# A change to a kernel

A Trainium2 kernel in raw Bass. Each change is traced through the code before it is run; then its result is given, and at the end why.

## The inputs

From the reference program:

~~~python
D_MODEL = 1024
BATCH = 1
SEQ = 1024
DEPTH = 1
D_LRU = 1024
LRU_HEADS = 16
LRU_BW = D_LRU // LRU_HEADS
RG_C = 8.0
CONV_K = 4
D_SSD = 1024
SSD_HEAD_DIM = 64
SSD_HEADS = D_SSD // SSD_HEAD_DIM
SSD_GROUPS = 4
SSD_STATE = 128
SSD_CHUNK = 128
SSD_CONV_DIM = D_SSD + 2 * SSD_GROUPS * SSD_STATE
D_MIX = D_LRU + D_SSD
IN_COLS = 2 * D_LRU + D_SSD + SSD_CONV_DIM + SSD_HEADS
MOE_GROUPS = 4
EXPERTS_PER_GROUP = 8
N_EXPERTS = MOE_GROUPS * EXPERTS_PER_GROUP
TOP_K = 2
D_EXPERT = 512
MOE_BLOCK = 128
EPS = 1e-6
kernel_name = "hybrid_rglru_ssd_hmoe_trunk"
~~~

The reference program's inputs, by name, type and shape:

~~~text
x: float32 [1, 1024, 1024]
norm_mix: float32 [1, 1024]
w_in: float32 [1, 1024, 5136]
lru_conv_w: float32 [1, 4, 1024]
lru_conv_b: float32 [1, 1024]
lru_wa: float32 [1, 16, 64, 64]
lru_ba: float32 [1, 16, 64]
lru_wx: float32 [1, 16, 64, 64]
lru_bx: float32 [1, 16, 64]
lru_lambda: float32 [1, 1024]
lru_norm: float32 [1, 1024]
ssd_conv_w: float32 [1, 4, 2048]
ssd_conv_b: float32 [1, 2048]
ssd_dt_bias: float32 [1, 16]
ssd_a_log: float32 [1, 16]
ssd_d: float32 [1, 16]
ssd_norm: float32 [1, 1024]
w_out: float32 [1, 2048, 1024]
norm_ffn: float32 [1, 1024]
w_coarse: float32 [1, 1024, 4]
b_coarse: float32 [1, 4]
w_fine: float32 [1, 4, 1024, 8]
b_fine: float32 [1, 4, 8]
w_gate: float32 [1, 32, 1024, 512]
w_up: float32 [1, 32, 1024, 512]
w_down: float32 [1, 32, 512, 1024]
final_norm: float32 [1024]
~~~

## The kernel

This version passes the check below. Parts that the changes do not touch are left out, as marked.

~~~python
from contextlib import ExitStack
import numpy as np
import concourse.bass as bass
from concourse import mybir
F32 = mybir.dt.float32
F32R = mybir.dt.float32r
I32 = mybir.dt.int32
ALU = mybir.AluOpType
ACT = mybir.ActivationFunctionType
AX_X = mybir.AxisListType.X
P = 128
D = 1024
SEQ = 1024
KT = D // P
TT = SEQ // P
NH = 16
HD = 64
NG = 4
CONV_K = 4
MG, EG = 4, 8
NE = MG * EG
DE = 512
EPS = 1e-6
DT_COL = 5 * D
GR = KT * P // 2
RAW, SPL = 5, 2
B_AT = 4
B_PER = 10
N_GR = B_AT + 8 * B_PER - 2
NR = MG + NE
MAX_OVER = 15
NBLK = NE + MAX_OVER + 1
CH = KT + DE // P
KD = DE // P
HL = 6
GU_AT, DN_AT = KT - CH, KT
DN_LAST = (NE - 1) * CH + KT
OVER_AT = NE * CH
PV_SIZES = dict(norm_mix=8, lru_cw=32, lru_cb=8, lru_ba=8, lru_bx=8, lam=8, lru_norm=8,
                ssd_norm=8, ssd_cw=64, ssd_cb=16, ssd_d=8)
PV = {}
for _n, _s in PV_SIZES.items():
    PV[_n] = sum(PV_SIZES[m] for m in list(PV_SIZES)[:list(PV_SIZES).index(_n)])
NPV = sum(PV_SIZES.values())
class Steps:
    def __init__(self, eng, sem):
        self.eng, self.sem, self.done, self.turn = eng, sem, 0, None
    def link(self, ins):
        ins.then_inc(self.sem, 1)
        self.done += 1
        self.eng.wait_ge(self.sem, self.done if self.turn is None else self.turn + self.done)
    def begin(self, i, per):
        self.turn, self.first, self.per = i * per, self.done, per
    def end(self, trips):
        assert self.done - self.first == self.per, (self.done - self.first, self.per)
        self.turn, self.done = None, self.first + trips * self.per
def link(eng, ins, sem, value):
    ins.then_inc(sem, 1)
    eng.wait_ge(sem, value)
def wait(eng, sem, value):
    if not (isinstance(value, int) and value <= 0):
        eng.wait_ge(sem, value)
def turns(eng, first, count, body, st=None, per=0):
    body(first)
    with eng.Fori(first + 1, first + count - 1) as i:
        if st:
            st.begin(i - (first + 1), per)
        body(i)
    if st:
        st.end(count - 2)
    body(first + count - 1)
def build(nc, a):
    with ExitStack() as ctx:
        def sb(name, shape, dt=F32):
            return ctx.enter_context(nc.sbuf_tensor(name, shape, dt))
        def sem(name):
            return ctx.enter_context(nc.semaphore(name))
        def dram(name, shape):
            return nc.dram_tensor(name, shape, F32).ap()
# ... lines 80 to 82 left out
        ps = ctx.enter_context(nc.psum_tensor("ps", [P, 8, 512], F32))
        def pair(b):
            return ps[:, b:b + 2, :].rearrange("p b n -> p (b n)")
# ... lines 86 to 90 left out
        stat = sb("stat", [P, 8, 16])
# ... lines 92 to 101 left out
        def hold(stack, name, shape, dt=F32):
            return stack.enter_context(nc.sbuf_tensor(name, shape, dt))
        XBC = hold(mixer, "XBC", [P, 16, SEQ])
        HR = hold(mixer, "HR", [P, KT, SEQ])
        def area_of(tile):
            def area(at, *dims):
                n = int(np.prod(dims))
                assert at + n <= tile.shape[1], (at, dims)
                t = tile[:, at:at + n]
                if len(dims) == 2:
                    return t.rearrange("p (a b) -> p a b", b=dims[1])
                if len(dims) == 3:
                    return t.rearrange("p (a b c) -> p a b c", b=dims[1], c=dims[2])
                return t
            return area
        first = ExitStack()
        XH = hold(first, "XH", [P, KT, SEQ], F32R)
        XL = hold(first, "XL", [P, KT, SEQ], F32R)
        tmp = hold(first, "tmp", [P, 8448])
        GH = hold(first, "GH", [P, SPL, GR], F32R)
        GL = hold(first, "GL", [P, SPL, GR], F32R)
# ... lines 123 to 130 left out
        HF = [HR[:, 2 + k, :].rearrange("p (k n) -> p k n", n=P) for k in range(2)]
        junk = HR[:, 4, :]
        NS = TT * NH
# ... lines 134 to 136 left out
        VR, ACS, EA = HR[0:NH, 6, :], HR[0:NH, 7, :], XBC[0:NH, 15, :]
# ... lines 138 to 140 left out
        YLH = hold(second, "YLH", [P, KT, SEQ], F32R)
        c_lo = hold(second, "c_lo", [P, 8448 + 2 * SPL * GR])
        area = area_of(c_hi)
        XDT, XW, SQL = area(0, D), area(1024, D), area(2048, D)
        BT, SM = area(3072, NG, P), area(3584, NG, P)
        EAB, STATE, YT, SQ = area(4096, KT, P), area(5120, D), area(6144, D), area(7168, D)
        area = area_of(c_lo)
        ZC = [area(1024 * k, KT, P) for k in range(2)]
        L = [area(2048, NH, P), area(8448, NH, P)]
        ACCL, ACCS = area(4096, D), area(5120, D)
        XC = area(6144, 12, P)
        XR = [area(at, 512) for at in (0, 512, 1024, 1536, 4096, 4608, 5120, 5632)]
        H2 = [area(0, D), area(1024, D)]
        H2T = area(4096, KT, P)
        JUNK = area(5120, D)
# ... lines 156 to 159 left out
        YSL = hold(third, "YSL", [P, KT, SEQ], F32R)
        hold(third, "over_x2", [P, KT, SEQ])
        YLL = hold(third, "YLL", [P, KT, SEQ], F32R)
        YSH = hold(third, "YSH", [P, KT, SEQ], F32R)
        LW = hold(third, "LW", [P, 2, KT, 512], F32R)
        hold(third, "over_h2", [P, 2048])
        SW = hold(third, "SW", [P, 2, 2, 512], F32R)
# ... lines 167 to 171 left out
        X2 = sb("X2", [P, TT, D])
        ring_gu = sb("ring_gu", [P, KT, D])
        XB, YB, SGH = sb("XB", [P, D]), sb("YB", [P, D]), sb("SGH", [P, 2 * DE])
        SG, HID = SGH[:, 0:DE], SGH[:, DE:2 * DE]
        XTH, XTL = sb("XTH", [P, D], F32R), sb("XTL", [P, D], F32R)
        HTH, HTL = sb("HTH", [P, DE], F32R), sb("HTL", [P, DE], F32R)
# ... lines 178 to 184 left out
        WH, WL = parts[0::2], parts[1::2]
        wr = stay[:, 1536:1536 + KT * NR].rearrange("p (k n) -> p k n", n=NR)
        LG = stay[:, 1824:1824 + TT * NR].rearrange("p (t n) -> p t n", n=NR)
        nrow = stay[:, 2112:2112 + 2 * D + NR]
# ... lines 189 to 218 left out
        w_in3 = [sem(f"w_in{k}") for k in range(3)]
        w_hi, w_lo, w_used, pass_mm, last_mm, evac, x2_done = map(
            sem, ("w_hi", "w_lo", "w_used", "pass_mm", "last_mm", "evac", "x2_done"))
        ss_mm, devo = sem("ss_mm"), sem("devo")
        dev2, inv2, h2_ready = sem("dev2"), sem("inv2"), sem("h2_ready")
        h2_out = [sem("h2_out0"), sem("h2_out1")]
        ht2_mm, ht2_act, lg_mm, lg_done = map(sem, ("ht2_mm", "ht2_act", "lg_mm", "lg_done"))
        rt = late[:, :, :].rearrange("p a n -> p (a n)")
        at = [0]
        def route_tile(*dims):
            n = int(np.prod(dims))
            t = rt[:, at[0]:at[0] + n]
            at[0] += n
            if len(dims) == 2:
                return t.rearrange("p (a b) -> p a b", b=dims[1])
            if len(dims) == 3:
                return t.rearrange("p (a b c) -> p a b c", b=dims[1], c=dims[2])
            return t
# ... lines 237 to 248 left out
        r_ge = route_tile(16, NE)
        rt_arg, rt_exp, rk_in, rk_mm, ab_in, tab_mm, tab_ready = map(
            sem, ("rt_arg", "rt_exp", "rk_in", "rk_mm", "ab_in", "tab_mm", "tab_ready"))
        wch_in = [sem(f"wch_in{j}") for j in range(CH)]
        hi_made, lo_made, ch_used, xb_in, xb_mm, xt_hi, xt_lo, sg_act, hid_ready = map(
            sem, ("hi_made", "lo_made", "ch_used", "xb_in", "xb_mm", "xt_hi", "xt_lo", "sg_act",
                  "hid_ready"))
        hidt_mm, ht_hi, ht_lo, yb_act, y_out = map(
            sem, ("hidt_mm", "ht_hi", "ht_lo", "yb_act", "y_out"))
        YL = [(late if t < 3 else ring_gu)[:, 2 * (t % 3):2 * (t % 3) + 2, :]
              for t in range(TT - 2)]
        YL += [ring_dn[:, 0:2, :], ring_dn[:, 2:4, :]]
        FSQ = late[:, 6, :]
        x3_ready, dev3, o_ready, out_done = map(sem, ("x3_ready", "dev3", "o_ready", "out_done"))
        block = ctx.enter_context(nc.Block())
        def param(name, i, k=0):
            return pv[:, bass.ds(i + (PV[name] + k), 1)]
        @block.sync
        def _(sp):
            for t in range(TT):
                sp.dma_start(xall[:, t, :], a["x"][t]).then_inc(x_in[t], 16)
                if t == 1:
                    sp.dma_start(pv[:, :], a["pv"]).then_inc(const_in, 16)
                    sp.dma_start(ident[:, :], a["ident"]).then_inc(const_in, 16)
                    sp.dma_start(tri[:, :], a["tri"]).then_inc(const_in, 16)
            def granule(at, slot):
                sp.dma_start(raw[:, slot % RAW, :], a["win"][bass.ds(at, 1)].rearrange(
                    "a p n -> p (a n)")).then_inc(g_in[slot % RAW], 16)
            def blocks(i):
                sp.dma_start(wblk, a["wblk"][bass.ds(i, 1)].rearrange(
                    "a p g n -> p (a g) n")).then_inc(wblk_in, 16)
# ... lines 280 to 298 left out
            def chunk_loads(c, p):
                wait(sp, ts_mm, c)
                sp.dma_start(XC, XBC[:, 0:12, bass.ds(c * P, P)]).then_inc(xc_in, 16)
                if isinstance(c, int) and c == 0:
                    sp.wait_ge(lru_done, 8)
                elif isinstance(c, int) and c == 1:
                    sp.wait_ge(g_used, N_GR)
                wait(sp, y_mm, c - 1)
                sp.dma_start(L[p], acs_d[:, bass.ds(c * P, P)].partition_broadcast(P)
                             ).then_inc(l_in[p], 16)
            def two_chunks(i):
                for p in range(2):
                    chunk_loads(i * 2 + p, p)
# ... lines 312 to 314 left out
            def w_granule(n):
                sp.dma_start(wraw[:, n % 3, :], a["wout"][n]).then_inc(w_in3[n % 3], 16)
            def x_half(m):
                sp.dma_start(XR[m % 8], a["x"][m % 8][:, m // 8 * 512:(m // 8 + 1) * 512]
                             ).then_inc(x_in[m % 8], 16)
# ... lines 320 to 325 left out
            sp.dma_start(wr, a["wr"]).then_inc(late_in, 16)
            sp.dma_start(nrow, a["nrow"].partition_broadcast(P)).then_inc(late_in, 16)
            sp.wait_ge(ss_mm, 1)
            for m in range(4, 8):
# ... lines 330 to 346 left out
            def load(j, e):
                sp.dma_start(ring[j], a["moe"][bass.ds(e * CH + j, 1)].rearrange(
                    "a p n -> p (a n)")).then_inc(wch_in[j], 16)
# ... lines 350 to 362 left out
            sp.wait_ge(tab_ready, 1)
            n_over = sp.value_load(over_i[0:1, 15:16], min_val=0, max_val=MAX_OVER)
            with sp.Fori(0, MAX_OVER) as o:
                with sp.If(n_over > o):
                    e = sp.value_load(over_i[0:1, bass.ds(o, 1)], min_val=0, max_val=NE - 1)
                    for j in range(CH):
                        sp.wait_ge(lo_made, o * CH + (OVER_AT - CH + 1 + j))
                        load(j, e)
            sp.wait_ge(y_out, n_over * 16 + NE * 16)
            for t in range(TT):
                sp.dma_start(YL[t], y_d.rearrange("(k t p) d -> t p k d", p=P, k=2)[t]
                             ).then_inc(x_in[t], 16)
            sp.wait_ge(out_done, 16 * TT)
        @block.tensor
        def _(pe):
            def project(at, slot, bank):
                for q in range(2):
                    pe.wait_ge(g_lo, at + (q + 1))
                    w = (slot + q) % SPL
                    for k in range(KT // 2):
                        col = slice(k * P, (k + 1) * P)
                        kk = q * (KT // 2) + k
                        for n, (wp, x) in enumerate(((GH, XH), (GH, XL), (GL, XH))):
                            for h in range(2):
                                mm = pe.matmul(ps[:, bank + h, :], wp[:, w, col],
# ... lines 388 to 417 left out
            pe.wait_ge(sp_exp, 3)
            def turn(i):
                at = i * B_PER + B_AT
                wait(pe, gate_act, i * 2)
                project(at, 0, 4)
                wait(pe, g_act, i)
                project(at + 2, 0, 0)
                pe.wait_ge(u_ready, i + 1)
                pe.wait_ge(wblk_in, i * 16 + 16)
                if isinstance(i, int) and i == 0:
                    pe.wait_ge(sp_exp, 5)
                for g in range(2):
                    for h in range(2):
                        mm = pe.matmul(ps[:, 6 - 2 * g + h, :], wblk[:, g, :],
                                       HR[:, bass.ds(i, 1), h * 512:(h + 1) * 512].rearrange(
                                           "p a n -> p (a n)"), start=True, stop=True)
                    mm.then_inc(gt_mm, 1)
                pe.wait_ge(z_act, i + 1)
                project(at + 4, 0, 2)
                pe.wait_ge(cv_e, i + 1)
                project(at + 6, 0, 0)
                if not (isinstance(i, int) and i == 7):
                    pe.wait_ge(cv_o, i + 1)
                    project(at + 8, 0, 2)
# ... lines 442 to 483 left out
            LP = [None]
            def two_chunks(i):
                for p in range(2):
                    LP[0] = L[p]
                    chunk(i * 2 + p)
# ... lines 489 to 495 left out
            def product(n, t, bank, parts, w):
                cols = slice(t * P, (t + 1) * P)
                k = n % KT
                for m, (y, wp) in enumerate(((parts[0], w[0]), (parts[0], w[1]),
                                             (parts[1], w[0]))):
                    mm = pe.matmul(ps[:, bank, :], y[:, k, cols], wp,
                                   start=(k == 0 and m == 0), stop=(k == KT - 1 and m == 2))
                return mm
# ... lines 504 to 519 left out
            for n in range(2, 3 * KT):
# ... lines 521 to 529 left out
                if n % KT < KT - 1:
                    mm.then_inc(w_used, 1)
            def last_half(t, half):
                for k in range(half * KT // 2, (half + 1) * KT // 2):
                    if t == 0:
                        pe.wait_ge(w_lo, 3 * KT + k + 1)
                    mm = product(3 * KT + k, t, t % 2, (YSH, YSL),
                                 [LW[:, q, k, :] for q in range(2)])
                if half == 1:
                    mm.then_inc(last_mm, 1)
            def turn_h2(t):
                pe.wait_ge(h2_ready, t + 1)
                if t >= 1:
                    pe.wait_ge(ht2_act, t)
                for k in range(KT):
                    mm = pe.transpose(ps[:, 4 + k // 4, (k % 4) * P:(k % 4 + 1) * P],
                                      H2[t % 2][:, k * P:(k + 1) * P], ident[:, :])
                mm.then_inc(ht2_mm, 1)
            def route(t):
                pe.wait_ge(ht2_act, t + 1)
                if t >= 1:
                    pe.wait_ge(lg_done, t)
                for k in range(KT):
                    mm = pe.matmul(ps[:, 6, 0:NR], H2T[:, k, :], wr[:, k, :],
                                   start=(k == 0), stop=(k == KT - 1))
                mm.then_inc(lg_mm, 1)
# ... lines 556 to 581 left out
            def turn_rows(count):
                pe.wait_ge(xb_in, count * 16)
                for k in range(KT):
                    mm = pe.transpose(ps[:, 2 + k // 4, (k % 4) * P:(k % 4 + 1) * P],
                                      XB[:, k * P:(k + 1) * P], ident[:, :])
                mm.then_inc(xb_mm, 1)
            def split_product(bank, hi, lo, k, at, slot, last):
                pe.wait_ge(lo_made, at + 1)
                rows = slice(k * P, (k + 1) * P)
                for n, (x, w) in enumerate(((hi, WH), (hi, WL), (lo, WH))):
                    for h in range(2):
                        mm = pe.matmul(ps[:, bank + h, :], x[:, rows],
                                       w[slot % HL][:, h * 512:(h + 1) * 512],
                                       start=(k == 0 and n == 0), stop=(last and n == 2))
                mm.then_inc(ch_used, 1)
            def gate_up(b, at, slot):
                pe.wait_ge(xt_lo, b + 1)
                pe.wait_ge(hid_ready, b)
                for k in range(KT):
                    split_product(0, XTH, XTL, k, at + k, slot + k, k == KT - 1)
            def down(b, at, slot):
                pe.wait_ge(ht_lo, b + 1)
                pe.wait_ge(yb_act, b)
                for k in range(KD):
                    split_product(5, HTH, HTL, k, at + k, slot + k, k == KD - 1)
            def turn_hidden(b):
                pe.wait_ge(hid_ready, b + 1)
                for k in range(KD):
                    mm = pe.transpose(ps[:, 4, k * P:(k + 1) * P], HID[:, k * P:(k + 1) * P],
                                      ident[:, :])
                mm.then_inc(hidt_mm, 1)
# ... lines 613 to 630 left out
        def _(act):
# ... lines 632 to 640 left out
            def upper(t):
                act.wait_ge(hf_ready, 2 * t + 2)
                act.activation(XH[:, :, t * P:(t + 1) * P], HF[t % 2], ACT.Copy
                               ).then_inc(xh_ready, 1)
            for t in range(TT):
                if t >= 2:
                    act.wait_ge(xt_ready, t - 1)
                act.activation(xn[t % 2], xall[:, t, :], ACT.Copy,
                               scale=stat[:, 2, t:t + 1]).then_inc(xn_ready, 1)
                if t >= 1:
                    upper(t - 1)
# ... lines 652 to 669 left out
            def z_tile(i):
                link(act, act.activation(A2, pair(2), ACT.Silu), z_act, i + 1)
                act.dma_start(z_d.rearrange("(j p) n -> j p n", p=P)[bass.ds(i, 1)].rearrange(
                    "a p n -> p (a n)"), A2).then_inc(z_out, 16)
# ... lines 674 to 676 left out
            act.wait_ge(dt_ready, 1)
            def turn(i):
                used = i * B_PER + B_AT
                two = lambda q: XBC[:, :, :].rearrange("p (i q) n -> p i q n", q=2)[
                    :, bass.ds(i, 1), q, :].rearrange("p a n -> p (a n)")
                xbc = lambda q: XBC[:, bass.ds(i * 2 + q, 1), :].rearrange("p a n -> p (a n)")
                act.wait_ge(g_used, used + 2)
                link(act, act.activation(HR[:, bass.ds(i, 1), :].rearrange("p a n -> p (a n)"), pair(4), ACT.Identity, bias=param("lru_cb", i),
                                         scale=param("lru_cw", i, 24)), tap_u, i + 1)
                act.wait_ge(g_used, used + 4)
                link(act, act.activation(xbc(0), pair(0), ACT.Identity,
                                         bias=param("ssd_cb", i * 2),
                                         scale=param("ssd_cw", i * 2, 48)), tap_e, i + 1)
                act.wait_ge(cv_e, i + 1)
                link(act, act.activation(two(0), two(0), ACT.Silu), silu_e, i + 1)
                act.wait_ge(gt_mm, i * 2 + 1)
                link(act, act.activation(TR, pair(6), ACT.Tanh,
                                         bias=prep[:, 0, bass.ds(i, 1)], scale=0.5),
                     gate_act, i * 2 + 1)
                act.wait_ge(gt_mm, i * 2 + 2)
                link(act, act.activation(TI, pair(4), ACT.Tanh,
                                         bias=prep[:, 1, bass.ds(i, 1)], scale=0.5),
                     gate_act, i * 2 + 2)
                st.link(act.activation(AA, TR, ACT.Exp, bias=prep[:, 2, bass.ds(i, 1)],
                                       scale=prep[:, 2, bass.ds(i, 1)]))
                st.link(act.activation(TR, TR, ACT.Tanh, bias=prep[:, 3, bass.ds(i, 1)],
                                       scale=prep[:, 3, bass.ds(i, 1)]))
                act.wait_ge(z_out, i * 16 + 16)
                link(act, act.activation(A2, AA, ACT.Square), a2_act, i + 1)
                act.wait_ge(g_used, used + 6)
                link(act, act.activation(xbc(1), pair(2), ACT.Identity,
                                         bias=param("ssd_cb", i * 2, 1),
                                         scale=param("ssd_cw", i * 2, 49)), tap_o, i + 1)
                act.wait_ge(m2_ready, i + 1)
                link(act, act.activation(A2, A2, ACT.Sqrt, bias=eps[:, 1:2]), sq_act, i + 1)
                act.wait_ge(cv_o, i + 1)
                link(act, act.activation(two(1), two(1), ACT.Silu), silu_o, i + 1)
                act.wait_ge(g_used, used + 8)
                wait(act, lru_g, i)
                link(act, act.activation(G, pair(0), ACT.Gelu_apprx_tanh), g_act, i + 1)
                if not (isinstance(i, int) and i == 7):
                    act.wait_ge(g_used, used + 10)
                    act.wait_ge(lru_done, i + 1)
                    z_tile(i + 1)
# ... lines 721 to 723 left out
            def decay_exp(c, p):
                act.wait_ge(diff_ready, c + 1)
                link(act, act.activation(L[p], L[p], ACT.Relu, scale=-1.0), clamped, c + 1)
                link(act, act.activation(L[p], L[p], ACT.Exp, scale=-1.0), e_ready, c + 1)
            def chunk(c, p, last=False):
# ... lines 729 to 737 left out
                act.activation(YLH[:, bass.ds(c, 1), :].rearrange("p a n -> p (a n)"), y,
                               ACT.Copy).then_inc(ylh_act, 1)
                if not last:
                    decay_exp(c + 1, 1 - p)
# ... lines 742 to 747 left out
            def decay_loads(c, p):
                wait(act, yt_done, c)
                for q in range(2):
                    act.dma_start(EAB[HD * q:HD * (q + 1)], ea_d.rearrange(
                        "(j q) s -> q j s", q=2)[q][:, bass.ds(c * P, P)
                        ].partition_broadcast(HD)).then_inc(ea_in, 16)
                wait(act, comb, c - 1)
                act.dma_start(ZC[p], z_d.rearrange("(j p) n -> p j n", p=P)[
                    :, :, bass.ds(c * P, P)]).then_inc(zc_in[p], 16)
# ... lines 757 to 770 left out
            for k in range(KT):
                act.activation(YSH[:, k, :], XBC[:, k, :], ACT.Copy).then_inc(ysh_act, 1)
            for t in range(TT):
                act.wait_ge(x2_done, t + 1)
# ... lines 775 to 786 left out
            link(act, act.activation(r_exp, r_exp, ACT.Exp), rt_exp, 1)
            def to_hi(j, b, at, slot):
                act.wait_ge(wch_in[j], b * 16 + 16)
                if not (isinstance(at, int) and at < HL):
                    act.wait_ge(ch_used, at + (1 - HL))
                act.activation(WH[slot % HL], ring[j], ACT.Copy).then_inc(hi_made, 1)
            def gates(b, used):
                act.wait_ge(ch_used, used)
                if not (isinstance(b, int) and b == 0):
                    act.wait_ge(hid_ready, b)
                act.activation(SG, ps[:, 0, :], ACT.Silu).then_inc(sg_act, 1)
            def rows_hi(b):
                act.wait_ge(xb_mm, b + 1)
                act.activation(XTH[:, :], pair(2), ACT.Copy).then_inc(xt_hi, 1)
            def hidden_hi(b):
                act.wait_ge(hidt_mm, b + 1)
                act.activation(HTH[:, :], ps[:, 4, :], ACT.Copy).then_inc(ht_hi, 1)
            def rows_out(b, used):
                act.wait_ge(ch_used, used)
                act.wait_ge(y_out, b * 16)
                act.activation(YB[:, :], pair(5), ACT.Copy).then_inc(yb_act, 1)
            act.wait_ge(lg_mm, TT)
            for p in range(2):
                act.wait_ge(h2_out[p], 16 * TT // 2)
            for j in range(HL):
                to_hi(j, 0, j, j)
            rows_hi(0)
            for j in range(HL, KT):
                to_hi(j, 0, j, j)
            gates(0, KT)
            rows_hi(1)
            for j in range(KT // 2):
                to_hi(j, 1, CH + GU_AT + j, GU_AT + j)
            hidden_hi(0)
            def turn(b, last):
                for j in range(KT // 2, KT):
                    to_hi(j, b, b * CH + (GU_AT + j), GU_AT + j)
                for j in range(KT, CH):
                    to_hi(j, b - 1, b * CH + (DN_AT - CH + j), DN_AT - CH + j)
                gates(b, b * CH + (GU_AT + KT))
                rows_hi(b + 1)
                if not last:
                    for j in range(KT // 2):
                        to_hi(j, b + 1, b * CH + (CH + GU_AT + j), GU_AT + j)
                hidden_hi(b)
                rows_out(b - 1, b * CH + DN_AT)
            with act.Fori(1, NE - 1) as b:
                turn(b, False)
            turn(NE - 1, True)
            for j in range(KT, CH):
                to_hi(j, NE - 1, DN_LAST - KT + j, DN_LAST - KT + j)
            rows_out(NE - 1, DN_LAST + KD)
            n_over = act.value_load(over_i[0:1, 15:16], min_val=0, max_val=MAX_OVER)
            with act.Fori(0, MAX_OVER) as o:
                with act.If(n_over > o):
                    for j in range(KT):
                        to_hi(j, o + NE, o * CH + (OVER_AT + j), j)
                    gates(o + NE, o * CH + (OVER_AT + KT))
                    rows_hi(o + (NE + 1))
                    for j in range(KT, CH):
                        to_hi(j, o + NE, o * CH + (OVER_AT + j), j)
                    hidden_hi(o + NE)
                    rows_out(o + NE, o * CH + (OVER_AT + CH))
            for t in range(TT):
                act.wait_ge(x3_ready, t + 1)
                st.link(act.activation(FSQ, X2[:, t, :], ACT.Square,
                                       accum_out=stat[:, 4, t:t + 1]))
                if t % 4 == 3:
                    half = slice(t - 3, t + 1)
                    link(act, act.activation(stat[:, 5, half], stat[:, 4, half], ACT.Sqrt,
                                             bias=eps[:, 0:1], scale=1.0 / D), dev3, t // 4 + 1)
            for t in range(TT):
                act.wait_ge(o_ready, t + 1)
                act.dma_start(a["out"][t], X2[:, t, :]).then_inc(out_done, 16)
        @block.vector
        def _(dve):
            st = Steps(dve, dve_step)
            st.link(dve.memset(eps[:, 0:1], EPS))
            dve.memset(eps[:, 1:2], 1e-30).then_inc(par_done, 1)
            link(dve, dve.memset(ones[:, :], 1.0), ones_ready, 1)
            dve.wait_ge(dev_ready, 1)
            link(dve, dve.reciprocal(stat[:, 2, 0:TT], stat[:, 1, 0:TT]), inv_ready, 1)
            dve.wait_ge(const_in, 48)
            def lower(t):
                dve.wait_ge(xh_ready, t + 1)
                cols = slice(t * P, (t + 1) * P)
                dve.tensor_tensor(XL[:, :, cols], HF[t % 2], XH[:, :, cols].bitcast(F32),
                                  ALU.subtract).then_inc(xl_ready, 1)
# ... lines 875 to 887 left out
            def softplus_tail(v, e, s, s2, p, out):
                st.link(dve.tensor_scalar(s, e, 2.0, None, ALU.add))
                st.link(dve.reciprocal(s, s))
                st.link(dve.tensor_tensor(s, s, e, ALU.mult))
                st.link(dve.tensor_tensor(s2, s, s, ALU.mult))
                st.link(dve.tensor_scalar(p, s2, 1.0 / 15, None, ALU.mult))
                for n in (13, 11, 9, 7, 5, 3):
                    st.link(dve.scalar_tensor_tensor(p, p, 1.0 / n, s2, ALU.add, ALU.mult))
                st.link(dve.scalar_tensor_tensor(p, p, 1.0, s, ALU.add, ALU.mult))
                st.link(dve.tensor_scalar(p, p, 2.0, None, ALU.mult))
                st.link(dve.scalar_tensor_tensor(out, v, 0.0, p, ALU.max, ALU.add))
            cols = lambda name: pv[:, PV[name]:PV[name] + 8]
            st.link(dve.tensor_scalar(prep[:, 0, :], cols("lru_ba"), 0.5, None, ALU.mult))
            st.link(dve.tensor_scalar(prep[:, 1, :], cols("lru_bx"), 0.5, None, ALU.mult))
            lam = slice(NS, NS + KT)
            th = lambda t: t.rearrange("p (c h) -> p c h", h=NH)
            st.link(dve.tensor_scalar(sv["v"][:, lam], cols("lam"), -1.0, None, ALU.mult))
# ... lines 905 to 928 left out
            def taps(acc, bank, name, i, stride, last_sem, count, col=0):
                for back in (1, 2, 3):
                    w = param(name, i, stride * (3 - back) + col)
                    ins = dve.scalar_tensor_tensor(
                        acc(back), pair(bank)[:, 0:SEQ - back], w, acc(back),
                        ALU.mult, ALU.add)
                    if back < 3:
                        st.link(ins)
                    else:
                        link(dve, ins, last_sem, count)
            def turn(i):
                part = lambda t, j: lambda n: t[:, bass.ds(j, 1), n:].rearrange(
                    "p a n -> p (a n)")
                hr = part(HR, i)
                dve.wait_ge(tap_u, i + 1)
                taps(hr, 4, "lru_cw", i, 8, u_ready, i + 1)
                dve.wait_ge(tap_e, i + 1)
                taps(part(XBC, i * 2), 0, "ssd_cw", i * 2, 16, cv_e, i + 1)
                dve.wait_ge(a2_act, i + 1)
                link(dve, dve.scalar_tensor_tensor(A2, A2, 1.0, TR, ALU.add, ALU.mult),
                     m2_ready, i + 1)
                st.link(dve.scalar_tensor_tensor(TI, TI, 1.0, hr(0), ALU.add, ALU.mult))
                dve.wait_ge(tap_o, i + 1)
                taps(part(XBC, i * 2 + 1), 2, "ssd_cw", i * 2, 16, cv_o, i + 1, 1)
                dve.wait_ge(sq_act, i + 1)
                st.link(dve.scalar_tensor_tensor(TI, TI, 0.5, A2, ALU.mult, ALU.mult))
                link(dve, dve.tensor_tensor_scan(hr(0), AA, TI, 0.0, ALU.mult, ALU.add),
                     lru_done, i + 1)
                dve.wait_ge(g_act, i + 1)
                link(dve, dve.tensor_tensor(hr(0), hr(0), G, ALU.mult), lru_g, i + 1)
# ... lines 959 to 962 left out
            def squares(c):
                dve.wait_ge(sqs, c + 1)
                dve.tensor_reduce(ACCS[:, bass.ds(c * P, P)],
                                  SQ.rearrange("p (k n) -> p n k", n=P), AX_X, ALU.add
                                  ).then_inc(accs, 1)
            def chunk(c, p, turn):
                col = lambda q: colv[:, q, bass.ds(c, 1), :].rearrange(
                    "p a h -> p (a h)").unsqueeze(2).to_broadcast([P, NH, HD])
# ... lines 971 to 1002 left out
                st.link(dve.tensor_tensor(s3(YT), s3(YT), y, ALU.add))
                dve.wait_ge(zc_in[p], turn * 16 + 16)
                link(dve, dve.tensor_tensor(y, s3(YT), ZC[p], ALU.mult), comb, c + 1)
            chunk(0, 0, 0)
# ... lines 1007 to 1015 left out
            def logits(t):
                dve.wait_ge(lg_mm, t + 1)
                link(dve, dve.tensor_tensor(LG[:, t, :], ps[:, 6, 0:NR], nrow[:, 2 * D:],
                                            ALU.add), lg_done, t + 1)
# ... lines 1020 to 1058 left out
            def first_max(vals, w, mx, eq, pos, out):
                st.link(dve.tensor_reduce(mx, vals, AX_X, ALU.max))
                st.link(dve.tensor_tensor(eq, vals, b3(mx, w), ALU.is_equal))
                st.link(dve.tensor_tensor(pos, eq, falling[:, 0:w].unsqueeze(1)
                                          .to_broadcast([P, TT, w]), ALU.mult))
                st.link(dve.tensor_reduce(r_pm, pos, AX_X, ALU.max))
                st.link(dve.tensor_tensor(out, pos, b3(r_pm, w), ALU.is_equal))
# ... lines 1066 to 1089 left out
            def per_choice(table, out):
                for k in range(2):
                    st.link(dve.tensor_tensor(r_tmp, r_M[k], table, ALU.mult))
                    st.link(dve.tensor_reduce(out[:, k * TT:(k + 1) * TT], r_tmp, AX_X, ALU.add))
            def multiples(vals, op, out):
                st.link(dve.tensor_scalar(out, vals, float(P), None, op))
                for m in range(2, TT):
                    st.link(dve.scalar_tensor_tensor(out, vals, float(P * m), out, op, ALU.add))
# ... lines 1098 to 1108 left out
            st.link(dve.tensor_tensor(r_os, r_os, r_eid, ALU.subtract))
            st.link(dve.tensor_scalar(r_g, r_J, 0.0, None, ALU.is_gt))
            st.link(dve.scalar_tensor_tensor(r_os, r_os, NE - 1.0, r_g, ALU.add, ALU.mult))
            st.link(dve.tensor_tensor(r_blk, r_os, r_eid, ALU.add))
# ... lines 1113 to 1120 left out
            st.link(dve.scalar_tensor_tensor(r_w1, r_exp[:, TT * MG:], 1.0, r_gw, ALU.add,
                                             ALU.mult))
            st.link(dve.reciprocal(wts[:, 0, :], r_w1))
            st.link(dve.tensor_tensor(wts[:, 1, :], wts[:, 0, :], r_exp[:, TT * MG:], ALU.mult))
            st.link(dve.tensor_tensor(r_ge, iota[:, 0:16].unsqueeze(2).to_broadcast([P, 16, NE]),
                                      r_oinc.unsqueeze(1).to_broadcast([P, 16, NE]), ALU.is_ge))
            st.link(dve.tensor_reduce(over[:, :], r_ge, AX_X, ALU.add))
            st.link(dve.tensor_scalar(over[:, :], over[:, :], NE - 1.0, None, ALU.min))
            st.link(dve.tensor_copy(over[:, 15:16], r_oinc[:, NE - 1:NE]))
            st.link(dve.tensor_copy(over_i[:, :], over[:, :]))
            dve.wait_ge(tab_mm, 1)
            st.link(dve.tensor_scalar(tab_f[:, 1, :], ps[:, 7, 0:NBLK], 0.0, 8192.0,
                                      ALU.is_equal, ALU.mult))
            st.link(dve.scalar_tensor_tensor(tab_f[:, 0, :], ps[:, 7, 0:NBLK], -1.0,
                                             tab_f[:, 1, :], ALU.add, ALU.add))
            st.link(dve.tensor_scalar(tab_f[:, 1, :], tab_f[:, 0, :], float(SEQ), -float(SEQ),
                                      ALU.is_ge, ALU.mult))
            st.link(dve.tensor_tensor(tab_f[:, 1, :], tab_f[:, 1, :], tab_f[:, 0, :], ALU.add))
            link(dve, dve.tensor_copy(tab_i[:, :, :], tab_f[:, :, :]), tab_ready, 1)
            def normed_rows(half):
                at = slice(4 * half, 4 * half + 4)
                dve.wait_ge(dev3, half + 1)
                st.link(dve.reciprocal(stat[:, 6, at], stat[:, 5, at]))
                for t in range(4 * half, 4 * half + 4):
                    dve.scalar_tensor_tensor(X2[:, t, :], X2[:, t, :], stat[:, 6, t:t + 1],
                                             nrow[:, D:2 * D], ALU.mult, ALU.mult
                                             ).then_inc(o_ready, 1)
            def to_lo(j, at, slot):
                dve.wait_ge(hi_made, at + 1)
                dve.tensor_tensor(WL[slot % HL], ring[j], WH[slot % HL].bitcast(F32),
                                  ALU.subtract).then_inc(lo_made, 1)
            def hidden(b):
                dve.wait_ge(sg_act, b + 1)
                dve.tensor_tensor(HID, SG, ps[:, 1, :], ALU.mult).then_inc(hid_ready, 1)
            def rows_lo(b):
                dve.wait_ge(xt_hi, b + 1)
                dve.tensor_tensor(XTL[:, :], pair(2), XTH[:, :].bitcast(F32),
                                  ALU.subtract).then_inc(xt_lo, 1)
            def hidden_lo(b):
                dve.wait_ge(ht_hi, b + 1)
                dve.tensor_tensor(HTL[:, :], ps[:, 4, :], HTH[:, :].bitcast(F32),
                                  ALU.subtract).then_inc(ht_lo, 1)
            rows_lo(0)
            dve.wait_ge(lo_made, HL)
            for j in range(HL, KT):
                to_lo(j, j, j)
            hidden(0)
            rows_lo(1)
            for j in range(KT // 2):
                to_lo(j, CH + GU_AT + j, GU_AT + j)
            hidden_lo(0)
            def turn(b, last):
                for j in range(KT // 2, KT):
                    to_lo(j, b * CH + (GU_AT + j), GU_AT + j)
                for j in range(KT, CH):
                    to_lo(j, b * CH + (DN_AT - CH + j), DN_AT - CH + j)
                hidden(b)
                rows_lo(b + 1)
                if not last:
                    for j in range(KT // 2):
                        to_lo(j, b * CH + (CH + GU_AT + j), GU_AT + j)
                hidden_lo(b)
            with dve.Fori(1, NE - 1) as b:
                turn(b, False)
            turn(NE - 1, True)
            for j in range(KT, CH):
                to_lo(j, DN_LAST - KT + j, DN_LAST - KT + j)
            n_over = dve.value_load(over_i[0:1, 15:16], min_val=0, max_val=MAX_OVER)
            with dve.Fori(0, MAX_OVER) as o:
                with dve.If(n_over > o):
                    for j in range(KT):
                        to_lo(j, o * CH + (OVER_AT + j), j)
                    hidden(o + NE)
                    rows_lo(o + (NE + 1))
                    for j in range(KT, CH):
                        to_lo(j, o * CH + (OVER_AT + j), j)
                    hidden_lo(o + NE)
            for t in range(TT):
                dve.wait_ge(x_in[t], 16 * 4)
                for k in range(2):
                    ins = dve.scalar_tensor_tensor(X2[:, t, :], YL[t][:, k, :],
                                                   wts[:, k, t:t + 1], X2[:, t, :],
                                                   ALU.mult, ALU.add)
                    if k == 0:
                        st.link(ins)
                    else:
                        ins.then_inc(x3_ready, 1)
                if t == 5:
                    normed_rows(0)
            normed_rows(1)
        @block.gpsimd
        def _(pool):
            st = Steps(pool, pool_step)
            def split(at, slot, loads):
                r, w = slot % RAW, slot % SPL
                pool.wait_ge(g_in[r], loads * 16)
                wait(pool, g_used, at + (1 - SPL))
                link(pool, pool.tensor_tensor(GH[:, w, :], raw[:, r, :],
                                        ones[:, 0:1].to_broadcast([P, GR]), ALU.mult),
                     g_hi, at + 1)
                pool.tensor_tensor(GL[:, w, :], raw[:, r, :], GH[:, w, :].bitcast(F32),
                                   ALU.subtract).then_inc(g_lo, 1)
            pool.wait_ge(ones_ready, 1)
            for at in range(B_AT):
                split(at, at, at // RAW + 1)
            def turn(i, count=B_PER):
                for g in range(count):
                    split(i * B_PER + (B_AT + g), B_AT + g,
                          i * (B_PER // RAW) + ((B_AT + g) // RAW + 1))
            with pool.Fori(0, 7) as i:
                turn(i)
            turn(7, B_PER - 2)
            wide = lambda name: pv[:, PV[name]:PV[name] + KT].unsqueeze(2).to_broadcast(
                [P, KT, P])
            def decays(c, p, turn):
                pool.wait_ge(l_in[p], turn * 16 + 16)
                link(pool, pool.tensor_tensor(
                    L[p], L[p], colv[:, 0, bass.ds(c, 1), :].rearrange("p a h -> p (a h)")
                    .unsqueeze(2).to_broadcast([P, NH, P]), ALU.subtract), diff_ready, c + 1)
            chunk_y = lambda c: XBC[:, 0:KT, bass.ds(c * P, P)]
            def chunk(c, p, turn, last=False):
                pool.wait_ge(xc_in, c * 16 + 16)
                y = chunk_y(c)
                link(pool, pool.tensor_tensor(y, y, wide("ssd_d"), ALU.mult), xd_ready, c + 1)
                if not last:
                    decays(c + 1, 1 - p, turn + p)
                pool.wait_ge(sql, c + 1)
                link(pool, pool.tensor_tensor(ACCL, ACCL, SQL, ALU.add), accl, c + 1)
# ... lines 1249 to 1289 left out
            pool.wait_ge(last_mm, TT)
            for j in range(HL):
                pool.wait_ge(hi_made, j + 1)
                pool.tensor_tensor(WL[j], ring[j], WH[j].bitcast(F32), ALU.subtract
# ... lines 1294 to 1298 left out
            def gather(b):
                if not (isinstance(b, int) and b == 0):
                    pool.wait_ge(xb_mm, b)
                st.link(pool.tensor_copy(idx_g[:, :], tab_i[:, 1, bass.ds(b, 1)]))
                pool.tensor_tensor(pad[:, 0:1], one, one, ALU.mult)
                pool.indirect_dma_start(
                    out=XB[:, :], out_offset=None, in_=h2_d,
                    in_offset=bass.IndirectOffsetOnAxis(ap=idx_g[:, 0:1], axis=0),
                    bounds_check=SEQ - 1, oob_is_err=False).then_inc(xb_in, 16)
            def scatter(b):
                pool.wait_ge(yb_act, b + 1)
                pool.wait_ge(y_out, b * 16)
                st.link(pool.tensor_copy(idx_s[:, :], tab_i[:, 0, bass.ds(b, 1)]))
                pool.tensor_tensor(pad[:, 1:2], one, one, ALU.mult)
                pool.indirect_dma_start(
                    out=y_d, out_offset=bass.IndirectOffsetOnAxis(ap=idx_s[:, 0:1], axis=0),
                    in_=YB[:, :], in_offset=None, bounds_check=2 * SEQ - 1,
                    oob_is_err=False).then_inc(y_out, 16)
            st.link(pool.memset(XB[:, :], 0.0))
            gather(0)
            gather(1)
            with pool.Fori(1, NE) as b:
                st.begin(b - 1, 2)
                gather(b + 1)
                scatter(b - 1)
            st.end(NE - 1)
            scatter(NE - 1)
            n_over = pool.value_load(over_i[0:1, 15:16], min_val=0, max_val=MAX_OVER)
            with pool.Fori(0, MAX_OVER) as o:
                with pool.If(n_over > o):
                    st.begin(o, 2)
                    gather(o + (NE + 1))
                    scatter(o + NE)
            pool.wait_ge(y_out, n_over * 16 + NE * 16)
            pool.wait_ge(scr_out, 32)
def kernel(**inputs):
    import concourse.bacc as bacc
    from concourse.bass_utils import run_bass_kernel_spmd
    f = {k: np.asarray(v) for k, v in inputs.items()}
    rows = lambda v: v.reshape(-1, P).T
    w_in = f["w_in"][0]
    w_dt = np.concatenate([w_in[:, DT_COL:], np.zeros((D, P - NH), np.float32)], axis=1)
    tiles = np.concatenate([w_in[:, :DT_COL], w_dt], axis=1).reshape(2, KT // 2, P, -1, P)
    tiles = tiles.transpose(3, 0, 2, 1, 4).reshape(-1, 2, P, GR)
    lru, gate, z, xbc, dt = 0, 8, 16, 24, 40
    order = [dt, z]
    for i in range(8):
        order += [lru + i, xbc + 2 * i, xbc + 2 * i + 1, gate + i, z + i + 1]
    win = tiles[order[:-1]].reshape(N_GR, P, GR)
    wblk = np.zeros((KT, P, 2, P), np.float32)
    for g, name in enumerate(("lru_wa", "lru_wx")):
        for q in range(2):
            s = slice(HD * q, HD * (q + 1))
            wblk[:, s, g, s] = f[name][0].reshape(KT, 2, HD, HD)[:, q]
    pv = np.concatenate([
        rows(f["norm_mix"][0]), rows(f["lru_conv_w"][0]), rows(f["lru_conv_b"][0]),
        rows(f["lru_ba"][0].reshape(-1)), rows(f["lru_bx"][0].reshape(-1)),
        rows(f["lru_lambda"][0]), rows(f["lru_norm"][0]), rows(f["ssd_norm"][0]),
        rows(f["ssd_conv_w"][0]), rows(f["ssd_conv_b"][0]),
        rows(np.repeat(f["ssd_d"][0], HD))], axis=1)
    hpar = np.stack([f["ssd_dt_bias"][0], f["ssd_a_log"][0]])
    wout = f["w_out"][0].reshape(2, KT, P, 2, 512).transpose(0, 3, 1, 2, 4).reshape(-1, P, 512)
    fine = f["w_fine"][0].transpose(1, 0, 2).reshape(D, NE)
    wr = np.concatenate([f["w_coarse"][0], fine], axis=1).reshape(KT, P, NR).transpose(1, 0, 2)
    nrow = np.concatenate([f["norm_ffn"][0], f["final_norm"], f["b_coarse"][0],
                           f["b_fine"][0].reshape(-1)])
    gu = np.stack([f["w_gate"][0].reshape(NE, KT, P, DE), f["w_up"][0].reshape(NE, KT, P, DE)],
                  axis=3).reshape(NE, KT, P, 2 * DE)
    moe = np.concatenate([gu, f["w_down"][0].reshape(NE, DE // P, P, D)], axis=1)
    n = np.arange(P, dtype=np.float32)
    tok = np.arange(TT)[None, :] * P + np.arange(P)[:, None]
    cst = np.concatenate([
        np.broadcast_to(n, (P, P)), tok + 1, SEQ + tok + 1,
        np.broadcast_to(EG - np.arange(EG), (P, EG)), n[:, None] < n[None, :]],
        axis=1).astype(np.float32)
    tri = (n[None, :] >= n[:, None]).astype(np.float32)
    arrays = {
        "x": f["x"].reshape(TT, P, D), "win": win, "wblk": wblk, "pv": pv,
        "hpar": hpar, "wout": wout, "wr": wr, "nrow": nrow, "moe": moe.reshape(NE * CH, P, D),
        "cst": cst, "tri": tri, "ident": np.eye(P, dtype=np.float32)}
    nc = bacc.Bacc("TRN2", target_bir_lowering=False, num_devices=1)
    a, feeds = {}, {}
    for name, v in arrays.items():
        feeds["in_" + name] = np.ascontiguousarray(v)
        a[name] = nc.dram_tensor("in_" + name, v.shape, F32, kind="ExternalInput").ap()
    a["out"] = nc.dram_tensor("out_x", (TT, P, D), F32, kind="ExternalOutput").ap()
    build(nc, a)
    r = run_bass_kernel_spmd(nc, [feeds], core_ids=[0])
    return r.results[0]["out_x"].reshape(1, SEQ, D)
~~~

## The check

Each version is built for the chip and then run in the instruction-level simulator with its race detector on. The run must end, and the outputs must be finite and agree with the reference within bounds. A version can fail by a data race, a semaphore race, a deadlock, NaN or inf, wrong values, a read of memory that it has not written, or a refusal by the build. The simulator fills memory that was never written with NaN and refuses most reads of bytes that still belong to an earlier tile. The race detector takes semaphore waits and drains, with what follows from them, as order. Queue order serves between TensorE's matmuls and transposes, except in the row-tile case below; on another engine it does not order a compute instruction's write after an earlier compute instruction's read, whatever the distance. It also counts as data races, when nothing orders them, two engines on one PSUM bank and 32-partition quadrant, reads included; two matmuls from different row tiles of one tiling mode into one bank and quadrant; and two Pool instructions in which different Q7 cores both read or both write the same 16 partitions, the cores being counted from each operand's start partition. A wait on an engine's compute instruction covers its earlier compute instructions. Most reads of SBUF or PSUM bytes last written under another tensor's name are refused, padding included.

## Change 1, to the kernel above

~~~diff
--- before.py
+++ after.py
@@ -259,7 +259,8 @@
               for t in range(TT - 2)]
         YL += [ring_dn[:, 0:2, :], ring_dn[:, 2:4, :]]
         FSQ = late[:, 6, :]
-        x3_ready, dev3, o_ready, out_done = map(sem, ("x3_ready", "dev3", "o_ready", "out_done"))
+        x3_ready, dev3, inv3, scaled, o_early, o_ready, out_done = map(
+            sem, ("x3_ready", "dev3", "inv3", "scaled", "o_early", "o_ready", "out_done"))
         block = ctx.enter_context(nc.Block())
         def param(name, i, k=0):
             return pv[:, bass.ds(i + (PV[name] + k), 1)]
@@ -372,6 +373,12 @@
             for t in range(TT):
                 sp.dma_start(YL[t], y_d.rearrange("(k t p) d -> t p k d", p=P, k=2)[t]
                              ).then_inc(x_in[t], 16)
+            for t in range(TT):
+                if t < TT // 2:
+                    sp.wait_ge(o_early, t + 1)
+                else:
+                    sp.wait_ge(o_ready, t - TT // 2 + 1)
+                sp.dma_start(a["out"][t], X2[:, t, :]).then_inc(out_done, 16)
             sp.wait_ge(out_done, 16 * TT)
         @block.tensor
         def _(pe):
@@ -828,25 +835,28 @@
                 if not last:
                     for j in range(KT // 2):
                         to_hi(j, b + 1, b * CH + (CH + GU_AT + j), GU_AT + j)
+                else:
+                    for j in range(KT, CH):
+                        to_hi(j, b, DN_LAST - KT + j, DN_LAST - KT + j)
                 hidden_hi(b)
                 rows_out(b - 1, b * CH + DN_AT)
             with act.Fori(1, NE - 1) as b:
                 turn(b, False)
             turn(NE - 1, True)
-            for j in range(KT, CH):
-                to_hi(j, NE - 1, DN_LAST - KT + j, DN_LAST - KT + j)
-            rows_out(NE - 1, DN_LAST + KD)
             n_over = act.value_load(over_i[0:1, 15:16], min_val=0, max_val=MAX_OVER)
             with act.Fori(0, MAX_OVER) as o:
                 with act.If(n_over > o):
-                    for j in range(KT):
+                    for j in range(HL):
+                        to_hi(j, o + NE, o * CH + (OVER_AT + j), j)
+                    rows_out(o + (NE - 1), o * CH + OVER_AT)
+                    for j in range(HL, KT):
                         to_hi(j, o + NE, o * CH + (OVER_AT + j), j)
                     gates(o + NE, o * CH + (OVER_AT + KT))
                     rows_hi(o + (NE + 1))
                     for j in range(KT, CH):
                         to_hi(j, o + NE, o * CH + (OVER_AT + j), j)
                     hidden_hi(o + NE)
-                    rows_out(o + NE, o * CH + (OVER_AT + CH))
+            rows_out(n_over + (NE - 1), n_over * CH + OVER_AT)
             for t in range(TT):
                 act.wait_ge(x3_ready, t + 1)
                 st.link(act.activation(FSQ, X2[:, t, :], ACT.Square,
@@ -855,9 +865,11 @@
                     half = slice(t - 3, t + 1)
                     link(act, act.activation(stat[:, 5, half], stat[:, 4, half], ACT.Sqrt,
                                              bias=eps[:, 0:1], scale=1.0 / D), dev3, t // 4 + 1)
-            for t in range(TT):
-                act.wait_ge(o_ready, t + 1)
-                act.dma_start(a["out"][t], X2[:, t, :]).then_inc(out_done, 16)
+                if t == 3:
+                    act.wait_ge(inv3, 1)
+                if 3 <= t < 7:
+                    act.activation(X2[:, t - 3, :], X2[:, t - 3, :], ACT.Copy,
+                                   scale=stat[:, 6, t - 3:t - 2]).then_inc(scaled, 1)
         @block.vector
         def _(dve):
             st = Steps(dve, dve_step)
@@ -1137,14 +1149,6 @@
                                       ALU.is_ge, ALU.mult))
             st.link(dve.tensor_tensor(tab_f[:, 1, :], tab_f[:, 1, :], tab_f[:, 0, :], ALU.add))
             link(dve, dve.tensor_copy(tab_i[:, :, :], tab_f[:, :, :]), tab_ready, 1)
-            def normed_rows(half):
-                at = slice(4 * half, 4 * half + 4)
-                dve.wait_ge(dev3, half + 1)
-                st.link(dve.reciprocal(stat[:, 6, at], stat[:, 5, at]))
-                for t in range(4 * half, 4 * half + 4):
-                    dve.scalar_tensor_tensor(X2[:, t, :], X2[:, t, :], stat[:, 6, t:t + 1],
-                                             nrow[:, D:2 * D], ALU.mult, ALU.mult
-                                             ).then_inc(o_ready, 1)
             def to_lo(j, at, slot):
                 dve.wait_ge(hi_made, at + 1)
                 dve.tensor_tensor(WL[slot % HL], ring[j], WH[slot % HL].bitcast(F32),
@@ -1179,12 +1183,13 @@
                 if not last:
                     for j in range(KT // 2):
                         to_lo(j, b * CH + (CH + GU_AT + j), GU_AT + j)
+                else:
+                    for j in range(KT, CH):
+                        to_lo(j, DN_LAST - KT + j, DN_LAST - KT + j)
                 hidden_lo(b)
             with dve.Fori(1, NE - 1) as b:
                 turn(b, False)
             turn(NE - 1, True)
-            for j in range(KT, CH):
-                to_lo(j, DN_LAST - KT + j, DN_LAST - KT + j)
             n_over = dve.value_load(over_i[0:1, 15:16], min_val=0, max_val=MAX_OVER)
             with dve.Fori(0, MAX_OVER) as o:
                 with dve.If(n_over > o):
@@ -1205,9 +1210,15 @@
                         st.link(ins)
                     else:
                         ins.then_inc(x3_ready, 1)
-                if t == 5:
-                    normed_rows(0)
-            normed_rows(1)
+                if t == 3 or t == TT - 1:
+                    half = slice(t - 3, t + 1)
+                    dve.wait_ge(dev3, t // 4 + 1)
+                    link(dve, dve.reciprocal(stat[:, 6, half], stat[:, 5, half]), inv3,
+                         t // 4 + 1)
+            for t in range(TT // 2, TT):
+                dve.scalar_tensor_tensor(X2[:, t, :], X2[:, t, :], stat[:, 6, t:t + 1],
+                                         nrow[:, D:2 * D], ALU.mult, ALU.mult
+                                         ).then_inc(o_ready, 1)
         @block.gpsimd
         def _(pool):
             st = Steps(pool, pool_step)
@@ -1322,13 +1333,20 @@
                 gather(b + 1)
                 scatter(b - 1)
             st.end(NE - 1)
-            scatter(NE - 1)
             n_over = pool.value_load(over_i[0:1, 15:16], min_val=0, max_val=MAX_OVER)
+            links = st.done
             with pool.Fori(0, MAX_OVER) as o:
                 with pool.If(n_over > o):
                     st.begin(o, 2)
                     gather(o + (NE + 1))
-                    scatter(o + NE)
+                    scatter(o + (NE - 1))
+            st.turn, st.done = n_over * 2, links
+            scatter(n_over + (NE - 1))
+            st.turn = None
+            for t in range(TT // 2):
+                pool.wait_ge(scaled, t + 1)
+                pool.tensor_tensor(X2[:, t, :], X2[:, t, :], nrow[:, D:2 * D], ALU.mult
+                                   ).then_inc(o_early, 1)
             pool.wait_ge(y_out, n_over * 16 + NE * 16)
             pool.wait_ge(scr_out, 32)
 def kernel(**inputs):
~~~

### Trace

1. Hunks in order.
 - Semaphores: `inv3`, `scaled` and `o_early` are added beside `x3_ready`, `dev3`, `o_ready` and `out_done`.
 - Sync: the eight output DMAs of `X2[:, t, :]` move here, gated by `o_early` (t<4) and `o_ready` (t≥4).
 - Scalar, MoE: the last down chunks' `to_hi` go inside `turn(NE-1, True)`; `rows_out` trails one block through the overflow loop, with a last call after it (YB, banks 5 and 6, `yb_act`).
 - Scalar, tail: `inv3` wait, four in-place scales of X2 tiles 0..3, `scaled`; output DMAs removed.
 - Vector: `normed_rows` removed; last `to_lo` calls moved; reciprocals into `stat[:, 6]` with `inv3`; scaling of tiles 4..7.
 - Pool: the scatter trails by one, `st.turn`/`st.done` are set by hand, and four multiplies of X2 by `nrow` increment `o_early`.

2. Chunk numbers in the last turn. With b=31, CH=12, GU_AT=-4, the gate/up chunks are 368..375 and the down chunks of 30 are 376..379. The moved calls use `DN_LAST - KT + j`, DN_LAST=380, so 380..383, slots 2..5 mod 6. A middle turn, b=5, converts `b * CH + (CH + GU_AT + j)` = 68..71 at the same place, slots -4..-1, which are 2..5 mod 6. Position and slots therefore agree; only the ring tile differs (j=8..11, `wch_in[j]` at 31*16+16=512).

3. Can those `to_hi` calls starve `hidden_hi(31)`, which now follows them? `act.wait_ge(ch_used, at + (1 - HL))` asks 375..378. `gates(31, 376)` has already had 376; 377 and 378 come from k=0 and 1 of `down(30)`. That product needs `ht_lo` 31 (from `hidden_lo(30)`, a turn back) and `yb_act` 30 (from `rows_out(29)`, a turn back). Nothing there needs `hidden_hi(31)`. The tensor queue's own order of these helpers is left out; a middle turn asks the same relative counts before `hidden_hi`.

4. Vector's moved calls: `dve.wait_ge(hi_made, at + 1)` asks 381..384 after `rows_lo(32)` and before `hidden_lo(31)`. Scalar issues those conversions after `rows_hi(32)` and before `hidden_hi(31)`, so neither engine waits on the other's later work. The ring tiles 8..11 are free to reload once lo_made reaches 380, which precedes both. WL's reuse follows from `hi_made`, itself behind the `ch_used` wait.

5. Overflow loop, o=0. `to_hi` for j=0..5 has at=384..389 and asks `ch_used` 379..384; 384 is the end of `down(31)`, which waits `yb_act` 31 from `rows_out(30)`, issued in the last turn. Then `rows_out(31, 384)` asks `y_out` 496, given by `scatter(30)` in the Pool loop's trip b=31. For j=6 and 7 the waits are 385 and 386, from gate/up of block 32, whose first six chunks are already converted. No cycle.

6. o=1: j=5 has at=401 and asks `ch_used` 396, the end of `down(32)`; that waited `yb_act` 32, given by `rows_out(31)` in trip 0. `rows_out(32, 396)` asks `y_out` 512 from `scatter(31)` in Pool's trip 0. At the largest count, 15, the last call is `rows_out(46, 564)`, and the last down chunk is 14*12+384+11=563, giving 564. With n_over=0 the call is `rows_out(31, 384)`.

7. Does the later evacuation collide with a product in banks 5 and 6? `down(b)` waits `yb_act` b, so block 32 cannot write those banks before `rows_out(31)` completes. Meanwhile gate/up writes banks 0 and 1, `turn_rows` 2 and 3, and `turn_hidden` 4. The Trainium skill's PSUM page makes collisions a matter of bank and quadrant, and these banks are disjoint. YB's overwrite is held by `act.wait_ge(y_out, b * 16)`.

8. Pool's lag. Trip o runs `gather(o + 33)`, asking `xb_mm` o+33: 33 for o=0, reached by `turn_rows` in turn 31. `rows_hi(33)` then needs that gather, which comes before `scatter(o + 31)`. The scatter asks `yb_act` o+32, supplied early in Scalar's same trip. After the loop, `scatter(n_over + 31)` indexes at most column 46 of the 48 in `tab_i`. Total scatters are 31+n_over+1, so `y_out` reaches n_over*16+512, the value Sync awaits.

9. The hand-set link count. Let `links` = L after `st.end`. In trip o, two copies wait 2o+L+1 and 2o+L+2. After n trips the semaphore is L+2n; `st.turn, st.done = n_over * 2, links` makes the last copy wait 2n+L+1, exactly its own increment. The untraced trips skipped by `If` add nothing. The unlinked `pad` write of the previous scatter is covered by this copy's wait, since a wait on an engine's compute instruction covers its earlier compute instructions.

10. Tail, first half. Vector at t=3 has issued `x3_ready` 4 and waits `dev3` 1. Scalar squares tiles 0..3, links, writes `stat[:, 5, 0:4]` and gives `dev3` 1, then waits `inv3` 1. Vector's linked reciprocal writes `stat[:, 6, 0:4]` and gives it. No loop: Scalar's wait comes after the increment Vector needs. Scales run at t=3,4,5,6 for tiles 0,1,2,3, four increments of `scaled`. Each tile's Square is already waited by `st.link`, and Vector's write by `x3_ready`.

11. Pool multiply: `pool.wait_ge(scaled, t + 1)` orders Scalar's in-place write before Pool's read and write. Both inputs and the output are SBUF float32, all 128 partitions from 0, so each Q7 core keeps its own rows. `nrow`: its load is behind Vector's earlier use in `logits`, and `x3_ready` then `scaled` carry that to Pool. Vector only reads `nrow` at the same time.

12. Second half: `dev3` 2 follows Scalar's waits on all eight `x3_ready` and the squares of tiles 4..7. So Vector's later in-place scaling is ordered after Scalar's reads and after its own `k == 1` writes, which carry no direct link. The reciprocal of columns 4:8 is linked through `inv3` 2; Scalar's scales read columns 0:4 only. `o_ready` gives 4, and Sync asks 1..4.

13. Output DMAs: t=0..3 wait `o_early` 1..4, t=4..7 `o_ready` 1..4, so `out_done` reaches 128. Sync issues its YL loads before these waits, and its final `y_out` wait is behind Pool's last scatter, which Pool issues before waiting `scaled`. No circle through Sync.

14. Removed waits: `act.wait_ge(o_ready, ...)` went with its DMAs, and `dev3` is waited at the new reciprocals. Three more semaphores are added; the total in use is partly left out.

15. Weighing: the riskiest new access is Pool's multiply of X2 tiles 0..3, shared between four engines in turn; `pool.wait_ge(scaled, t + 1)` closes it. The counts at n_over=0, a middle trip and 15 agree. What remains is the tensor queue's unprinted order. The forecast is a pass.

Verdict before the run: it passes the check (chance of passing: 88 in 100).

### Result

The version passed the check.

## Why change 1 passed

A near version deadlocked:

~~~text
DeadlockException: Deadlock detected!
simulate(): machine quiescent with 17 timeline(s) still parked — deadlock:
  core 0 I-4340: parked on SemWait { wait: SyncWait { sync_type: semaphore, id: 245, ant_name: Some("x3_ready"), wait_mode: sem_ge_imm, wait_value: Some(1), wait_reg: None }, receive_overhead_ns: 8 }
  core 0 I-5609: parked on SemWait { wait: SyncWait { sync_type: semaphore, id: 102, ant_name: Some("x_in0"), wait_mode: sem_ge_imm, wait_value: Some(64), wait_reg: None }, receive_overhead_ns: 7 }
[cut]
~~~

From that version to this one:

~~~diff
--- before.py
+++ after.py
@@ -1335,4 +1335,5 @@
             st.end(NE - 1)
             n_over = pool.value_load(over_i[0:1, 15:16], min_val=0, max_val=MAX_OVER)
+            links = st.done
             with pool.Fori(0, MAX_OVER) as o:
                 with pool.If(n_over > o):
@@ -1340,5 +1341,5 @@
                     gather(o + (NE + 1))
                     scatter(o + (NE - 1))
-            st.turn, st.done = n_over * 2, st.done
+            st.turn, st.done = n_over * 2, links
             scatter(n_over + (NE - 1))
             st.turn = None
~~~

The fragile place is the link count of Pool's last scatter, which now follows a runtime-length loop. Write L for the count after `st.end(NE - 1)`. Python builds the `If` body once, and its two `st.link` copies leave `st.done` at L+2. At run time, n_over trips add 2·n_over increments. `links = st.done`, taken before the loop, followed by `st.turn, st.done = n_over * 2, links`, makes the last copy wait for 2·n_over+L+1, its own increment.

The near version kept `st.done`, so that copy waited for 2·n_over+L+3. Nothing supplies the two missing increments: Pool likely parks there, its entry being in the cut part of the message. The last scatter is then never issued and `y_out` stays 16 short of `n_over * 16 + NE * 16`. Sync issues no `YL` loads, Vector waits at `dve.wait_ge(x_in[t], 16 * 4)` and Scalar at `act.wait_ge(x3_ready, t + 1)`. These fit the printed waits on `x_in0` for 64 (I-5609) and on `x3_ready` for 1 (I-4340); the engines are read from the code.

The deciding rule is in `Steps.link`: it waits for `self.turn + self.done`.

On a chip. No chip run of this version is shown, and a pass in the simulator leaves that open.

The trace in hindsight. Step 9 decided it: it derived 2n+L+1 and matched it to the copy's own increment, the exact value the near version missed by two. Recounted: chunks 380 to 383, `ch_used` 379 to 384, `rows_out(46, 564)`, 48 columns in `tab_i` and 128 on `out_done` all agree with the code. Steps 3, 8 and 15 rested partly on the tensor queue's left-out order; the pass settles that doubt for the checked run. The closures in steps 10 to 13 rest on printed waits, except that step 11's order after the load of `nrow`, taken through `logits`, rests on a wait on `late_in` that is in the lines left out. The run does not say which value of n_over occurred, so it does not show that the ends 0 and 15 were both run.

To carry over. When work with counted waits is moved behind a loop whose trip count is read at run time, check that the builder's count is restored to its value before the loop, since building the body once has already advanced it. Then compare the next wait with the increments really made.
